# Operand roles in the first modulation matmuls, and how their result reaches M[0] and M[1]

A Trainium2 kernel in Tile, reviewed for correctness before it was run.

## The reference

~~~python
import jax, jax.numpy as jnp
from jax import lax
import numpy as np
D_MODEL = 1024
BATCH = 1
SEQ = 512
DEPTH = 1
GRID_W = 64
CTX_LEN = 256
CONF_WIDTH = D_MODEL
CONF_KERNEL = 31
LRU_WIDTH = 1280
LRU_BLOCKS = 10
LRU_BLOCK_W = LRU_WIDTH // LRU_BLOCKS
LRU_CONV = 4
LRU_PAD = (2, 1)
LRU_C = 8.0
FFN_HIDDEN = 2816
N_MOD = 9
EPS = 1e-6
COL_LRU_X = 2 * CONF_WIDTH
COL_LRU_G = COL_LRU_X + LRU_WIDTH
COL_GATE = COL_LRU_G + LRU_WIDTH
D_IN = COL_GATE + 2 * D_MODEL
kernel_name = "hybrid_conformer_rglru_prefix_block"
def rmsnorm(x, g):
    x32 = x.astype(jnp.float32)
    y = x32 * lax.rsqrt(jnp.mean(x32 * x32, axis=-1, keepdims=True) + EPS)
    return y.astype(x.dtype) * g
def layernorm(x, g, b):
    x32 = x.astype(jnp.float32)
    mu = jnp.mean(x32, axis=-1, keepdims=True)
    xc = x32 - mu
    y = xc * lax.rsqrt(jnp.mean(xc * xc, axis=-1, keepdims=True) + EPS)
    return y.astype(x.dtype) * g + b
def modulate(x, shift, scale):
    return x * (1 + scale) + shift
def depthwise_conv(x, w, b, pad):
    y = lax.conv_general_dilated(x, w[:, None, :], window_strides=(1,), padding=[pad],
                                 dimension_numbers=("NWC", "WIO", "NWC"),
                                 feature_group_count=x.shape[-1])
    return y + b
def swiglu(x, w_up, w_down):
    g, u = jnp.split(x @ w_up, 2, axis=-1)
    return (jax.nn.silu(g) * u) @ w_down
def grid_pos_embedding(seq_len, dim):
    rows = seq_len // GRID_W
    t = jnp.arange(rows * GRID_W)
    row = (t // GRID_W).astype(jnp.float32)
    col = (t % GRID_W).astype(jnp.float32)
    q = dim // 4
    omega = 1.0 / (10000.0 ** (jnp.arange(q, dtype=jnp.float32) / q))
    er = row[:, None] * omega
    ec = col[:, None] * omega
    return jnp.concatenate([jnp.sin(er), jnp.cos(er), jnp.sin(ec), jnp.cos(ec)], axis=-1)
def _combine(left, right):
    a1, b1 = left
    a2, b2 = right
    return a1 * a2, a2 * b1 + b2
def linear_scan(a, b, h0, reverse):
    first = -1 if reverse else 0
    b = b.at[:, first].add(a[:, first] * h0)
    _, h = lax.associative_scan(_combine, (a, b), axis=1, reverse=reverse)
    return h
def rglru_direction(xr, w_a, b_a, w_x, b_x, lam, h0, reverse):
    B, T, _ = xr.shape
    xb = xr.reshape(B, T, LRU_BLOCKS, LRU_BLOCK_W)
    r = jax.nn.sigmoid(jnp.einsum("bthi,hij->bthj", xb, w_a).reshape(B, T, LRU_WIDTH) + b_a)
    ig = jax.nn.sigmoid(jnp.einsum("bthi,hij->bthj", xb, w_x).reshape(B, T, LRU_WIDTH) + b_x)
    log_a = -LRU_C * r.astype(jnp.float32) * jax.nn.softplus(-lam.astype(jnp.float32))
    a = jnp.exp(log_a)
    bb = jnp.sqrt(-jnp.expm1(2.0 * log_a)) * (ig * xr).astype(jnp.float32)
    return linear_scan(a, bb, h0, reverse)
def rglru_scans(u_x, lp, h0f, h0b):
    xr = depthwise_conv(u_x, lp["w_lru_conv"], lp["b_lru_conv"], LRU_PAD)
    hf = rglru_direction(xr, lp["w_rec_gate"][0], lp["b_rec_gate"][0], lp["w_in_gate"][0],
                         lp["b_in_gate"][0], lp["lru_lambda"][0], h0f, False)
    hb = rglru_direction(xr, lp["w_rec_gate"][1], lp["b_rec_gate"][1], lp["w_in_gate"][1],
                         lp["b_in_gate"][1], lp["lru_lambda"][1], h0b, True)
    return xr, hf, hb
def conformer_branch(u_glu, lp):
    v, gt = jnp.split(u_glu, 2, axis=-1)
    u = v * jax.nn.sigmoid(gt)
    u = depthwise_conv(u, lp["w_dw"], lp["b_dw"], (CONF_KERNEL // 2, CONF_KERNEL // 2))
    u = jax.nn.silu(layernorm(u, lp["g_ln"], lp["b_ln"]))
    return u @ lp["w_conf_out"]
def mixer(h, lp, h0f, h0b):
    proj = h @ lp["w_in"] + lp["b_in"]
    y_conf = conformer_branch(proj[..., :COL_LRU_X], lp)
    xr, hf, hb = rglru_scans(proj[..., COL_LRU_X:COL_LRU_G], lp, h0f, h0b)
    y_lru = ((hf + hb).astype(xr.dtype) * jax.nn.gelu(proj[..., COL_LRU_G:COL_GATE])) @ lp["w_lru_out"]
    g_conf, g_lru = jnp.split(jax.nn.sigmoid(proj[..., COL_GATE:]), 2, axis=-1)
    y = (g_conf * y_conf + g_lru * y_lru) @ lp["w_out"]
    return y, hf[:, -1], hb[:, 0]
def context_lru_states(hc, lp):
    u_x = hc @ lp["w_in"][:, COL_LRU_X:COL_LRU_G] + lp["b_in"][COL_LRU_X:COL_LRU_G]
    h0 = jnp.zeros((hc.shape[0], LRU_WIDTH), jnp.float32)
    _, hf, hb = rglru_scans(u_x, lp, h0, h0)
    return hf[:, -1], hb[:, 0]
def layer(x, xc, c, c_ctx, lp, update_context):
    m = jnp.split((jax.nn.silu(c) @ lp["w_mod"] + lp["b_mod"])[:, None, :], N_MOD, axis=-1)
    mc = jnp.split((jax.nn.silu(c_ctx) @ lp["w_mod"] + lp["b_mod"])[None, None, :], N_MOD, axis=-1)
    x = x + 0.5 * m[2] * swiglu(modulate(rmsnorm(x, lp["g_n1"]), m[0], m[1]), lp["w_ffn1_up"], lp["w_ffn1_down"])
    xc = xc + 0.5 * mc[2] * swiglu(modulate(rmsnorm(xc, lp["g_n1"]), mc[0], mc[1]), lp["w_ffn1_up"], lp["w_ffn1_down"])
    hc = modulate(rmsnorm(xc, lp["g_n2"]), mc[3], mc[4])
    if update_context:
        h0 = jnp.zeros((hc.shape[0], LRU_WIDTH), jnp.float32)
        yc, hf_c, hb_c = mixer(hc, lp, h0, h0)
        xc = xc + mc[5] * yc
    else:
        hf_c, hb_c = context_lru_states(hc, lp)
    h = modulate(rmsnorm(x, lp["g_n2"]), m[3], m[4])
    y, _, _ = mixer(h, lp, hf_c, hb_c)
    x = x + m[5] * y
    x = x + 0.5 * m[8] * swiglu(modulate(rmsnorm(x, lp["g_n3"]), m[6], m[7]), lp["w_ffn2_up"], lp["w_ffn2_down"])
    if update_context:
        xc = xc + 0.5 * mc[8] * swiglu(modulate(rmsnorm(xc, lp["g_n3"]), mc[6], mc[7]), lp["w_ffn2_up"], lp["w_ffn2_down"])
    return x, xc
def setup_inputs(seed: int = 0) -> dict:
    key = jax.random.key(seed)
    ks = jax.random.split(key, 32)
    L, D, F = DEPTH, D_MODEL, FFN_HIDDEN
    def nrm(k, shape, scale=1.0):
        return scale * jax.random.normal(k, shape, jnp.float32)
    u = jax.random.uniform(ks[23], (L, 2, LRU_WIDTH), jnp.float32, minval=0.9, maxval=0.999)
    a = u ** (1.0 / LRU_C)
    lam = jnp.log(a) - jnp.log1p(-a)
    return {
        "x": nrm(ks[0], (BATCH, SEQ, D)),
        "c": nrm(ks[1], (BATCH, D)),
        "ctx": nrm(ks[2], (BATCH, CTX_LEN, D)),
        "c_ctx": nrm(ks[3], (D,)),
        "w_mod": nrm(ks[4], (L, D, N_MOD * D), 0.5 * D ** -0.5),
        "b_mod": nrm(ks[5], (L, N_MOD * D), 0.02),
        "g_n1": 1.0 + nrm(ks[6], (L, D), 0.1),
        "w_ffn1_up": nrm(ks[7], (L, D, 2 * F), D ** -0.5),
        "w_ffn1_down": nrm(ks[8], (L, F, D), F ** -0.5),
        "g_n2": 1.0 + nrm(ks[9], (L, D), 0.1),
        "w_in": nrm(ks[10], (L, D, D_IN), D ** -0.5),
        "b_in": nrm(ks[11], (L, D_IN), 0.02),
        "w_dw": nrm(ks[12], (L, CONF_KERNEL, CONF_WIDTH), CONF_KERNEL ** -0.5),
        "b_dw": nrm(ks[13], (L, CONF_WIDTH), 0.02),
        "g_ln": 1.0 + nrm(ks[14], (L, CONF_WIDTH), 0.1),
        "b_ln": nrm(ks[15], (L, CONF_WIDTH), 0.02),
        "w_conf_out": nrm(ks[16], (L, CONF_WIDTH, D), CONF_WIDTH ** -0.5),
        "w_lru_conv": nrm(ks[17], (L, LRU_CONV, LRU_WIDTH), LRU_CONV ** -0.5),
        "b_lru_conv": nrm(ks[18], (L, LRU_WIDTH), 0.02),
        "w_rec_gate": nrm(ks[19], (L, 2, LRU_BLOCKS, LRU_BLOCK_W, LRU_BLOCK_W), LRU_BLOCK_W ** -0.5),
        "b_rec_gate": nrm(ks[20], (L, 2, LRU_WIDTH), 0.02),
        "w_in_gate": nrm(ks[21], (L, 2, LRU_BLOCKS, LRU_BLOCK_W, LRU_BLOCK_W), LRU_BLOCK_W ** -0.5),
        "b_in_gate": nrm(ks[22], (L, 2, LRU_WIDTH), 0.02),
        "lru_lambda": lam,
        "w_lru_out": nrm(ks[24], (L, LRU_WIDTH, D), LRU_WIDTH ** -0.5),
        "w_out": nrm(ks[25], (L, D, D), D ** -0.5),
        "g_n3": 1.0 + nrm(ks[26], (L, D), 0.1),
        "w_ffn2_up": nrm(ks[27], (L, D, 2 * F), D ** -0.5),
        "w_ffn2_down": nrm(ks[28], (L, F, D), F ** -0.5),
        "g_final": 1.0 + nrm(ks[29], (D,), 0.1),
    }
def reference(x, c, ctx, c_ctx, w_mod, b_mod, g_n1, w_ffn1_up, w_ffn1_down, g_n2, w_in, b_in,
              w_dw, b_dw, g_ln, b_ln, w_conf_out, w_lru_conv, b_lru_conv, w_rec_gate, b_rec_gate,
              w_in_gate, b_in_gate, lru_lambda, w_lru_out, w_out, g_n3, w_ffn2_up, w_ffn2_down,
              g_final):
    x = x + grid_pos_embedding(x.shape[1], x.shape[2]).astype(x.dtype)[None]
    xc = ctx
    for i in range(DEPTH):
        lp = dict(w_mod=w_mod[i], b_mod=b_mod[i], g_n1=g_n1[i], w_ffn1_up=w_ffn1_up[i],
                  w_ffn1_down=w_ffn1_down[i], g_n2=g_n2[i], w_in=w_in[i], b_in=b_in[i],
                  w_dw=w_dw[i], b_dw=b_dw[i], g_ln=g_ln[i], b_ln=b_ln[i], w_conf_out=w_conf_out[i],
                  w_lru_conv=w_lru_conv[i], b_lru_conv=b_lru_conv[i], w_rec_gate=w_rec_gate[i],
                  b_rec_gate=b_rec_gate[i], w_in_gate=w_in_gate[i], b_in_gate=b_in_gate[i],
                  lru_lambda=lru_lambda[i], w_lru_out=w_lru_out[i], w_out=w_out[i], g_n3=g_n3[i],
                  w_ffn2_up=w_ffn2_up[i], w_ffn2_down=w_ffn2_down[i])
        x, xc = layer(x, xc, c, c_ctx, lp, i < DEPTH - 1)
    y = rmsnorm(x, g_final)
    return y
_drawn_inputs = setup_inputs
def setup_inputs(seed=0):
    import zlib
    import numpy as np
    out = dict(_drawn_inputs(seed))
    spreads = {}
    factors = {'ctx': 14.212,
     'g_n1': 4.24,
     'b_in': 2.744,
     'b_dw': 8.0,
     'g_ln': 6.146,
     'b_ln': 45.988,
     'b_lru_conv': 3.184,
     'b_rec_gate': 64.0,
     'b_in_gate': 27.139,
     'g_n3': 5.088}
    for name, (base, spread) in spreads.items():
        noise = np.random.default_rng([zlib.crc32(name.encode()), seed]).standard_normal(out[name].shape)
        drawn = base * np.exp(spread * noise) if base else spread * noise
        out[name] = __import__('jax').numpy.asarray(drawn.astype(out[name].dtype))
    for name, factor in factors.items():
        out[name] = (out[name] * factor).astype(out[name].dtype)
    return out
~~~

## The kernel before

This version passed the check below.

Parts that the change does not touch are left out, as marked.

~~~python
from contextlib import ExitStack
import numpy as np
import concourse.bass as bass
import concourse.tile as tile
from concourse import mybir
from concourse._compat import with_exitstack
F32 = mybir.dt.float32
F32R = mybir.dt.float32r
BF16 = mybir.dt.bfloat16
AF = mybir.ActivationFunctionType
ALU = mybir.AluOpType
P = 128
D = 1024
KB = D // P
SEQ = 512
CTX = 256
ALL = CTX + SEQ
F = 2816
FB = F // P
GROUPS = {True: (4, 4, 4, 4, 2, 4), False: (6, 6, 6, 4)}
HMAX = {True: 4, False: 6}
KORD = (0, 2, 4, 6, 1, 3, 5, 7)
LRU = 1280
LB = LRU // P
TAPS = 31
PAD = TAPS // 2
LT = 4
EPS = 1e-6
LOW = 5000
LNAT = 3
ORDER = (
    "c0 f0 f1 w0 a0 c1 f2 s0 w1 a1 f3 c2 g0 o0 s1 w2 o1 a2 s2 c3 f4 w3 s3 f5 w4 a4 g1 o2 o3 f6 s4 w5 "
    "a5 f7 c4 s5 g2 o4 w6 o5 a6 f8 s6 c5 w7 s7 w8 g3 a8 f9 s8 o6 o7 g4 c6 w9 s9 o8 o9"
)
LATE = {0: 7}
UB, TC_, TA, T2 = 4, 8, 4, 8
NPE = 8
NB = 2
BUFS = {"ux": 2, "acc": 1, "xr": 3, "xh": 2, "xl": 2, "r": 3, "ig": 3, "a": 3, "ge": 2, "wgh": 1, "wgl": 1}
PET = {7: 5}
SK = 3
DGB = 3
PAT = {6: 0, 7: 3}
RB, WB = 4, 3
GRID_W = 64
UW = 2 + CTX + 4 + SEQ + 1
XO = CTX + 4
VECS = [
    ("c", 16), ("b_mod", 72), ("g1", 8),
    ("g2", 8), ("g3", 8), ("gf", 8), ("b_in", 52), ("b_dw", 8), ("g_ln", 8), ("b_ln", 8),
    ("b_lc", 10), ("w_dw", 8 * TAPS), ("w_lc", LB * LT), ("b_rec", 20), ("b_ig", 20), ("lam", 20),
]
VOFF = {}
_o = 0
for _n, _s in VECS:
    VOFF[_n] = (_o, _s)
    _o += _s
NV = _o
NVA = VOFF["g2"][0]
@with_exitstack
def block_kernel(ctx: ExitStack, tc: tile.TileContext, io):
    nc = tc.nc
    const = ctx.enter_context(tc.tile_pool(name="const", bufs=1))
    wp = ctx.enter_context(tc.tile_pool(name="wp", bufs=3))
    big = ctx.enter_context(tc.tile_pool(name="big", bufs=1))
    dram = ctx.enter_context(tc.tile_pool(name="dram", bufs=1, space=bass.MemoryType.DRAM))
    V, S, T, GP = nc.vector, nc.scalar, nc.tensor, nc.gpsimd
    def f32(ap):
        return ap.bitcast(F32)
    def region(name, side=None):
        st = ExitStack()
        return st, st.enter_context(tc.tile_pool(name=name, bufs=1, side=side, reuse_waits="tile"))
    temps, last = {}, {}
    def tmp(n=ALL, dt=F32):
        return temps["pool"].tile([P, temps["w"]], dt, name="t", tag="t", bufs=temps["bufs"])[:, :n]
    def keep(tag, n=ALL, dt=F32):
        return temps["pool"].tile([P, n], dt, name=tag, tag=tag)
    def set_temps(pool, w, bufs):
        temps.update(pool=pool, w=w, bufs=bufs)
    PS = {}
    def psum_phase(name, pairs, singles):
        if PS:
            PS["stack"].close()
        st = ExitStack()
        pool = st.enter_context(tc.tile_pool(name=name, bufs=1, space=bass.MemoryType.PSUM, reuse_waits="tile"))
        PS.update(stack=st, pool=pool, pairs=pairs, singles=singles)
    def psum():
        return PS["pool"].tile([P, 1024], F32, name="ps", bufs=PS["pairs"])
    def psum_small():
        return PS["pool"].tile([P, 512], F32, name="psm", bufs=PS["singles"])
    def psum_two():
        if PS["singles"]:
            return [psum_small() for _ in range(2)]
        p_ = psum()
        return [p_[:, :512], p_[:, 512:]]
    psum_phase("psA", 0, 8)
    vec = const.tile([P, NV], F32, name="vec")
    nc.sync.dma_start(vec[:, :NVA], io["vec"][:, :NVA])
    def v_(name, a=0, b=None):
        o, s = VOFF[name]
        return vec[:, o + a:o + (s if b is None else b)]
    x = big.tile([P, KB, SEQ], F32, name="x", tag="x")
    X = [x]
    nh = big.tile([P, KB, SEQ], F32R, name="nh")
    nl = big.tile([P, KB, SEQ], F32R, name="nl")
    regN, N = region("regN", "right")
    nhc = N.tile([P, KB, CTX], F32R, name="nhc")
    nlc = N.tile([P, KB, CTX], F32R, name="nlc")
    regQ, Q = region("regQ", "right")
    regA, A = region("regA", "right")
    xc = Q.tile([P, KB, CTX], F32, name="xc")
    pos = A.tile([P, 288], F32, name="pos")
    set_temps(Q, ALL, TA)
    ones = const.tile([P, P], F32, name="ones")
    GP.memset(ones, 1.0)
    epst = const.tile([P, 1], F32, name="epst")
    GP.memset(epst, EPS)
    tiny = const.tile([P, 1], F32, name="tiny")
    GP.memset(tiny, 2.0 ** -100)
    def split(src, hi, lo):
        S.activation(hi, src, AF.Copy)
        V.tensor_tensor(lo, src, f32(hi), op=ALU.subtract)
    def wload(src, n):
        raws = []
        for a in range(0, n, 1024):
            raw = wp.tile([P, 1024], F32, name="raw", bufs=RB)
            m = min(1024, n - a)
            last["load"] = nc.sync.dma_start(raw[:, :m], src[:, a:a + m])
            raws.append(raw)
        return raws
    def wsplit(raws, i, n, kb, into=None):
        if into is None:
            hi = wp.tile([P, 1024], F32R, name="whi", bufs=WB)
            lo = wp.tile([P, 1024], F32R, name="wlo", bufs=WB)
        else:
            hi, lo = into
        with tc.high_priority():
            split(raws[i][:, :n], hi[:, :n], lo[:, :n])
        r = "p (k m) -> p k m"
        return hi[:, :n].rearrange(r, k=kb), lo[:, :n].rearrange(r, k=kb)
    def mm(ps, w, k, movh, movl, first, last, wk=None):
        wk = k if wk is None else wk
        hi, lo = w
        for p_, h in zip(ps, movh):
            T.matmul(p_, hi[:, wk, :], h, start=first, stop=False)
        for p_, l in zip(ps, movl):
            T.matmul(p_, hi[:, wk, :], l, start=False, stop=False)
        for p_, h in zip(ps, movh):
            T.matmul(p_, lo[:, wk, :], h, start=False, stop=last)
    def both(t, k):
        return [t[0][:, k], t[1][:, k]]
    def lat(t, k):
        return [t[1][:, k]]
    nhs, nls = (nhc, nh), (nlc, nl)
    def ps_both(ps):
        return [ps[:, 256:512], ps[:, 512:1024]]
    cs = const.tile([P, KB, 2], F32, name="cs")
    S.activation(cs.rearrange("p k j -> p (k j)"), v_("c"), AF.Silu)
    c32 = A.tile([P, KB, P], F32, name="c32", tag="cb1")
    V.memset(c32, 0.0)
    V.tensor_copy(c32.rearrange("p k (q r) -> p k q r", q=4)[:, :, :, 0:2],
                  cs[:, :, None, :].to_broadcast([P, KB, 4, 2]))
    def mod_first(k):
        ps = psum_small()
        raw = wload(io["wmod01"][k], 2048)
        last["mod"] = last["load"]
        for i in range(KB):
            T.matmul(ps[:, :256], c32[:, i, :], raw[i // 4][:, (i % 4) * 256:(i % 4 + 1) * 256],
                     start=(i == 0), stop=(i == KB - 1))
        tt = A.tile([P, 256], F32, name="tt", bufs=2)
        V.transpose(tt, ps[:, :256])
        tv = tt.rearrange("p (B q r) -> p B q r", B=2, q=4)
        for q in range(4):
            r = slice(32 * q, 32 * q + 32)
            for B in range(2):
                V.tensor_tensor(M[B][r, k, :], tv[r, B, q, 0:2],
                                v_("b_mod", B * KB + k, B * KB + k + 1)[r].to_broadcast([32, 2]), op=ALU.add)
    def mod_tile(i):
        return const.tile([P, KB, 2], F32, name=f"m{i}")
    M, G = {}, {}
    M[0], M[1] = mod_tile(0), mod_tile(1)
    G1 = const.tile([P, KB, 2], F32, name="G1")
    cb = [A.tile([P, D], F32, name="cb0")]
    def load_cb():
        cb.append(A.tile([P, D], F32, name="cb1", tag="cb1"))
        for j in range(2):
            with tc.issue_after(last["mod"].ins):
                nc.sync.dma_start(cb[j], io["cc"][j:j + 1].to_broadcast([P, D]))
            with tc.issue_after(last["exp"].ins):
                S.activation(cb[j], cb[j], AF.Silu)
    def mod_block(block, out, js):
        raw = wload(io["wmod"][block], 1024)[0]
        for j in js:
            o = A.tile([P, D], BF16, name="junk") if j else raw
            V.scalar_tensor_tensor(o, raw, 1.0, cb[j], op0=ALU.mult, op1=ALU.mult, accum_out=out[:, j:j + 1])
    def mod_steps(i):
        M[i] = mod_tile(i)
        js = (1, 0) if i < 5 else (0,)
        for k in range(KB):
            mod_block(2 * (KB - NPE) + (i - 2) * KB + k, M[i][:, k], js)
            if k == KB - 1:
                bm = v_("b_mod", i * KB, i * KB + KB)[:, :, None].to_broadcast([P, KB, len(js)])
                m = M[i][:, :, :len(js)]
                V.tensor_tensor(m, m, bm, op=ALU.add)
                if i == 2:
                    V.tensor_copy(vec[:, NVA:NVA + 1], m[:, 0, :1])
                    nc.sync.dma_start(vec[:, NVA:], io["vec"][:, NVA:])
                if i in (2, 5, 8):
                    V.tensor_scalar(m, m, 0.5, None, op0=ALU.mult)
                if i in (4, 7):
                    G[i] = scale_of("g2" if i == 4 else "g3", i, n=len(js))
            yield
    mods = (None for i in range(2, 9) for _ in mod_steps(i))
    def more_mods(n=1):
        for _ in range(n):
            next(mods, None)
    def scale_of(name, i, a=0, b=KB, out=None, n=2):
        g = out if out is not None else const.tile([P, KB, 2], F32, name=f"G{i}")
        gv = v_(name, a, b)[:, :, None].to_broadcast([P, b - a, n])
        V.scalar_tensor_tensor(g[:, a:b, :n], M[i][:, a:b, :n], 1.0, gv, op0=ALU.add, op1=ALU.mult)
        return g
    class Squares:
        def __init__(self, tag, w, fast=False):
            self.acc, self.w, self.fast = keep(tag, w), w, fast
        def add(self, src, b):
            if b == 0:
                return S.activation(self.acc, src, AF.Square)
            self.last = tmp(self.w)
            sq = S.activation(self.last, src, AF.Square)
            if b < KB - 1 or not self.fast:
                V.tensor_tensor(self.acc, self.acc, self.last, op=ALU.add)
            return sq
        def total(self, ps):
            T.matmul(ps, ones, self.acc, start=True, stop=not self.fast)
            if self.fast:
                T.matmul(ps, ones, self.last, start=False, stop=True)
    def squares_pair():
        return Squares("acc", SEQ), Squares("accc", CTX)
    def sq_both(sq, b):
        sq[0].add(x[:, b], b)
        return sq[1].add(xc[:, b], b)
    def rstd(sq, tag):
        ps = psum()[:, 512:] if PS["pairs"] else psum_small()
        sq.total(ps[:, :sq.w])
        return rstd_of(ps[:, :sq.w], sq.w, tag)
    LNEXP = "natural_log_exp_and_others"
    def rstd_of(ps, w, tag="rs"):
        vv, y = tmp(w), keep(tag, w)
        S.activation(y, ps, AF.Ln, scale=1.0 / D, bias=epst)
        last["exp"] = S.activation(y, y, AF.Exp, scale=-0.5)
        V.tensor_scalar(vv, ps, 1.0 / D, EPS, op0=ALU.mult, op1=ALU.add)
        q = tmp(w)
        S.activation(q, y, AF.Square, scale=0.5 ** 0.5)
        V.tensor_tensor(q, q, vv, op=ALU.mult)
        V.scalar_tensor_tensor(y, q, 1.5, y, op0=ALU.subtract, op1=ALU.mult, reverse0=True)
        return y
    def mod_split(xs, rs, g, s, k, col, hi, lo):
        n = tmp(xs.shape[-1])
        sh = s[:, k, col:col + 1]
        V.scalar_tensor_tensor(n, xs, g[:, k, col:col + 1], rs, op0=ALU.mult, op1=ALU.mult)
        S.activation(hi, n, AF.Identity, bias=sh)
        V.scalar_tensor_tensor(lo, n, sh, f32(hi), op0=ALU.add, op1=ALU.subtract)
    def norm_lat(k, rs, g, s, c=slice(0, SEQ)):
        mod_split(X[0][:, k, c], rs, g, s, k, 0, nh[:, k, c], nl[:, k, c])
    def norm_ctx(k, rs, g, s):
        mod_split(xc[:, k], rs, g, s, k, 1, nhc[:, k], nlc[:, k])
    class Operands:
        def __init__(self, nw):
            self.nw, self.free, self.parts = nw, [], {}
        def place(self, regions, **tags):
            self.free += [[r, 0] for r in regions]
            for tag, n in tags.items():
                for k in range(4):
                    self.parts[tag, k] = [self.take(n * self.nw) for _ in range(2)]
        def take(self, n):
            f = next(f for f in self.free if f[1] + n <= f[0].shape[-1])
            f[1] += n
            return f[0][:, f[1] - n:f[1]]
        def put(self, tag, k, src, half=None):
            hi, lo = self.parts[tag, k]
            if half is not None:
                c = slice(half * self.nw, (half + 1) * self.nw)
                hi, lo = hi[:, c], lo[:, c]
            split(src, hi, lo)
        def sums(self, k, b11, b12, b21, b22):
            nw = self.nw
            ta, tb = tmp(2 * nw), tmp(2 * nw)
            sub = ALU.subtract
            V.tensor_tensor(tb[:, :nw], b11, b12, op=sub)
            V.tensor_tensor(ta[:, nw:], b12, b22, op=sub)
            V.tensor_tensor(ta[:, :nw], b11, ta[:, nw:], op=sub)
            V.tensor_tensor(tb[:, nw:], b21, ta[:, :nw], op=sub)
            self.put("ta", k, ta)
            self.put("tb", k, tb)
        WHERE = {1: ("b1", 0), 2: ("b2", 0), 3: ("b2", 1), 4: ("tb", 1), 5: ("tb", 0), 6: ("ta", 0), 7: ("ta", 1)}
        def of(self, p, k):
            tag, half = self.WHERE[p]
            c = slice(half * self.nw, (half + 1) * self.nw)
            hi, lo = self.parts[tag, k]
            return hi[:, c], lo[:, c]
    class UpWeights:
        def __init__(self, reg, src):
            self.pool, self.src = reg, src
            self.raw, self.at = None, {}
        def load(self):
            if self.raw is None:
                self.raw = wload(self.src, 2048)
        def a(self):
            self.load()
            w = self.pair(self.raw[0])
            self.at.update({1: (w, 0), 2: (w, 4)})
        def b(self):
            r0, r1 = self.raw
            add = ALU.add
            s = self.pool[0].tile([P, 1024], F32, name="s21")
            self.s4 = self.pool[0].tile([P, 512], F32, name="s4")
            V.tensor_tensor(s[:, 512:], r1[:, :512], r1[:, 512:], op=add)
            V.tensor_tensor(s[:, :512], s[:, 512:], r0[:, :512], op=add)
            w = self.pair(s)
            self.at.update({6: (w, 0), 5: (w, 4)})
            V.tensor_tensor(self.s4, s[:, :512], r0[:, 512:], op=add)
            V.tensor_tensor(r1[:, :512], r1[:, :512], r0[:, :512], op=add)
        def c(self):
            w = self.pair(self.raw[1])
            self.at.update({7: (w, 0), 4: (w, 4)})
        def d(self):
            into = [self.pool[0].tile([P, 512], F32R, name=f"w4{t}") for t in "hl"]
            split(self.s4, *into)
            self.at[3] = ([t.rearrange("p (k m) -> p k m", k=4) for t in into], 0)
        def pair(self, src):
            into = [wp.tile([P, 1024], F32R, name=t, bufs=WB) for t in ("whi", "wlo")]
            split(src, *into)
            return [t.rearrange("p (k m) -> p k m", k=8) for t in into]
        def all(self):
            self.a()
            self.b()
            self.c()
            self.d()
    def product(ps, w, p, ops, first):
        (hi, lo), o = w.at[p]
        for k in range(4):
            h, l = ops.of(p, k)
            kw = {} if first else {"skip_group_check": True}
            T.matmul(ps, hi[:, o + k, :], h, start=first and k == 0, stop=False, **kw)
            T.matmul(ps, hi[:, o + k, :], l, start=False, stop=False, **kw)
            T.matmul(ps, lo[:, o + k, :], h, start=False, stop=k == 3, **kw)
    class UpBlock:
        def __init__(self, w, ops):
            self.w, self.ops, self.nw = w, ops, ops.nw
            self.ps, self.v = {}, None
        def mm(self, p, bank):
            first = bank not in self.ps
            if first:
                self.ps[bank] = psum_small()[:, :self.nw]
            product(self.ps[bank], self.w, p, self.ops, first)
        def one(self):
            self.mm(1, 1)
            self.v = tmp(2 * self.nw)
            S.activation(self.v[:, :self.nw], self.ps[1], AF.Copy)
        def two(self):
            self.mm(2, 1)
            self.g = tmp(2 * self.nw)
            S.activation(self.g[:, :self.nw], self.ps[1], AF.Silu)
        def rest(self, steps, begun):
            nw, ps = self.nw, self.ps
            sub = ALU.subtract
            if not begun:
                self.one()
            v = self.v
            self.mm(5, 3)
            S.activation(v[:, nw:], ps[3], AF.Copy)
            self.mm(6, 2)
            if begun:
                g = self.g
            else:
                g = self.g = tmp(2 * nw)
            V.tensor_tensor(g[:, nw:], ps[2], v[:, :nw], op=sub)
# ... lines 378 to 395 left out
    def ffn(reg, up, downs, gate, two, ops, begin, parts, between):
# ... lines 397 to 423 left out
        for gi, gs in enumerate(groups):
            hs = reg[0].tile([P, 2 * HMAX[two] * w], F32R, name="H")
# ... lines 426 to 487 left out
    HALVES = slice(0, SEQ // 2), slice(SEQ // 2, SEQ)
# ... lines 489 to 499 left out
    for b in range(KB):
        xv = x[:, b].rearrange("p (r c) -> p r c", c=GRID_W)
        if b < 4:
            t = er[:, b, :, None].to_broadcast([P, 8, GRID_W])
        else:
            t = ec[:, b - 4, None, :].to_broadcast([P, 8, GRID_W])
        V.tensor_tensor(xv, xv, t, op=ALU.add)
        sq = sq_both(acc1, b)
# ... lines 508 to 511 left out
    xr = A.tile([P, KB * ALL], F32, name="xr", tag="H").rearrange("p (k n) -> p k n", k=KB)
# ... lines 513 to 515 left out
    nbx = A.tile([P, 26 * 384], F32R, name="nbx")
# ... lines 517 to 519 left out
    def hook1():
        for k in range(KB):
# ... lines 522 to 524 left out
            b = xr[:, k]
            for j, c in ((1, slice(0, CTX)), (0, slice(CTX, ALL))):
                S.activation(b[:, c], b[:, c], AF.Identity, scale=G1[:, k, j:j + 1], bias=M[0][:, k, j:j + 1])
            if k % 2 == 0:
                ops1.put("b1", k // 2, b[:, :ALL // 2])
            else:
                ops1.put("b2", k // 2, b)
                ops1.sums(k // 2, *(xr[:, q, c] for q in (k - 1, k) for c in (slice(0, ALL // 2), slice(ALL // 2, ALL))))
        load_cb()
    def done_lat():
# ... lines 535 to 542 left out
    saved = dram.tile([P, KB, SEQ], F32, name="saved")
    acc2 = squares_pair()
    ffn([A], io["up1"], [io[f"down1_{g}"] for g in range(len(GROUPS[True]))], 2, True, ops1, hook1,
        [(slice(CTX, ALL), lambda d: x[:, d], 0, acc2[0], done_lat),
         (slice(0, CTX), lambda d: xc[:, d], 1, acc2[1], done_ctx)], lambda n=1: more_mods(n))
    psum_phase("psB", 3, 2)
    lam = v_("lam")
    la = A.tile([P, 6, 20], F32, name="la")
    e, s_, s2, q, sp, rc = (la[:, i] for i in range(6))
    sp24 = const.tile([P, 2, 20], F32, name="sp24")
# ... lines 553 to 567 left out
    bh = const.tile([P, 92], F32, name="bh")
    V.tensor_scalar(bh[:, :52], v_("b_in"), 0.5, None, op0=ALU.mult)
    V.tensor_scalar(bh[:, 52:], vec[:, VOFF["b_rec"][0]:VOFF["b_rec"][0] + 40], 0.5, None, op0=ALU.mult)
    hb_in, hb_v, hb_g, hb_rec, hb_ig = (bh[:, a:b] for a, b in ((0, 52), (0, 8), (8, 16), (52, 72), (72, 92)))
# ... lines 572 to 574 left out
    def blocks(pool, tag, bufs, dt=F32R, n=1):
        return [pool.tile([P, SEQ], dt, name=f"{tag}{i}", tag=tag, bufs=bufs) for i in range(n)]
    cv = big.tile([P, KB, SEQ], F32, name="cv", tag="x")
    B = regB = None
    def work(tag, n=ALL, dt=F32):
        return B.tile([P, n], dt, name=tag, tag=tag, bufs=BUFS[tag])
    b_in = v_("b_in")
    wdw = v_("w_dw").rearrange("p (b k) -> p b k", b=KB)
    wlc = v_("w_lc").rearrange("p (b k) -> p b k", b=LB)
    b_dw, b_lc, b_rec, b_ig = v_("b_dw"), v_("b_lc"), v_("b_rec"), v_("b_ig")
    def after_first():
        nonlocal B, regB
# ... lines 587 to 589 left out
    def conv_block(j, hook=None):
        raw = wload(io["wvg"][j], 2048)
        p_ = psum_two()
        wts = [(i, wsplit(raw, i, 1024, KB)) for i in range(2)]
        order = [(k, t) for k in range(KB) for t in wts] if j == 0 else [(k, t) for t in wts[::-1] for k in range(KB)]
        for k, (i, wt) in order:
# ... lines 596 to 598 left out
        u = Y.tile([P, SEQ + 2 * PAD], F32, name="u", tag="u", bufs=UB)
# ... lines 600 to 602 left out
        sg = Y.tile([P, SEQ], F32, name="sg", bufs=2)
# ... lines 604 to 607 left out
    def conv_taps(j, u):
        o = cv[:, j, :]
        n_pe = PET.get(j, 0)
        if n_pe:
            pc = psum_small()
            for t in range(n_pe):
                dg = C.tile([P, P], F32, name="dg", bufs=DGB)
# ... lines 615 to 657 left out
    def lru_scan(b, gated):
        R, I, A_ = zip(*gated)
# ... lines 660 to 682 left out
    def lru_gate(i):
        raw = wload(io["wlg"][i], 2048)
        p_ = psum_two()
        for j in range(2):
            wt = wsplit(raw, j, 1024, KB)
            for k in range(KB):
                mm([p_[j]], wt, k, [nh[:, k]], [nl[:, k]], k == 0, k == KB - 1)
# ... lines 690 to 729 left out
    yh = C.tile([P, LB, SEQ], F32R, name="yh", tag="yh")
    set_temps(C, SEQ, TC_)
    ident = C.tile([P, P], F32, name="ident")
# ... lines 733 to 790 left out
    uh = C.tile([P, KB, SEQ], F32R, name="uh", tag="yh")
    ul = blocks(Y, "y", LB + 1, n=KB)
    uhb = [uh[:, j] for j in range(KB)]
    g_ln, b_ln = v_("g_ln"), v_("b_ln")
    for j in range(KB):
        n = tmp(SEQ)
# ... lines 797 to 799 left out
    X[0] = x = big.tile([P, KB, SEQ], F32, name="x2", tag="x")
# ... lines 801 to 812 left out
    HW = SEQ // 2
    b0 = E.tile([P, KB, HW], F32, name="b0")
# ... lines 815 to 839 left out
    acc4 = []
    gf = v_("gf")
    regD = [None]
    reg2 = []
    def hook2():
# ... lines 845 to 848 left out
        ops2.place([DD.tile([P, 24 * HW], F32R, name="nb2")], ta=2, tb=2)
# ... lines 850 to 883 left out
def _layout(i):
# ... lines 885 to 888 left out
    parts = {
        "c": np.stack([_cols(i["c"][0]), _cols(i["c_ctx"])], -1).reshape(P, -1),
        "b_mod": _cols(i["b_mod"][0]), "g1": _cols(i["g_n1"][0]),
        "g2": _cols(i["g_n2"][0]), "g3": _cols(i["g_n3"][0]), "gf": _cols(i["g_final"]),
        "b_in": _cols(i["b_in"][0]), "b_dw": _cols(i["b_dw"][0]), "g_ln": _cols(i["g_ln"][0]),
# ... lines 894 to 925 left out
def kernel(**inputs):
# ... lines 927 to 930 left out
    io = {k: nc.dram_tensor(f"in_{k}", v.shape, F32, kind="ExternalInput").ap() for k, v in arrays.items()}
    io["out"] = nc.dram_tensor("out_y", (KB, P, SEQ), F32, kind="ExternalOutput").ap()
# ... lines 933 to 938 left out
~~~

## The change

The first two modulation vectors are computed with the weight block as the stationary operand and the two-column `cs` as the moving operand. The product then lands with the output feature on the partition, which is the layout that M[0] and M[1] need. This removes the padded `c32` tile, the 32x32 vector transpose and the eight per-quadrant bias adds. One `tensor_scalar` per vector now adds the bias on the way out of PSUM.

~~~diff
--- before.py
+++ after.py
@@ -155,27 +155,18 @@
     def ps_both(ps):
         return [ps[:, 256:512], ps[:, 512:1024]]
     cs = const.tile([P, KB, 2], F32, name="cs")
     S.activation(cs.rearrange("p k j -> p (k j)"), v_("c"), AF.Silu)
-    c32 = A.tile([P, KB, P], F32, name="c32", tag="cb1")
-    V.memset(c32, 0.0)
-    V.tensor_copy(c32.rearrange("p k (q r) -> p k q r", q=4)[:, :, :, 0:2],
-                  cs[:, :, None, :].to_broadcast([P, KB, 4, 2]))
     def mod_first(k):
         ps = psum_small()
         raw = wload(io["wmod01"][k], 2048)
         last["mod"] = last["load"]
-        for i in range(KB):
-            T.matmul(ps[:, :256], c32[:, i, :], raw[i // 4][:, (i % 4) * 256:(i % 4 + 1) * 256],
-                     start=(i == 0), stop=(i == KB - 1))
-        tt = A.tile([P, 256], F32, name="tt", bufs=2)
-        V.transpose(tt, ps[:, :256])
-        tv = tt.rearrange("p (B q r) -> p B q r", B=2, q=4)
-        for q in range(4):
-            r = slice(32 * q, 32 * q + 32)
-            for B in range(2):
-                V.tensor_tensor(M[B][r, k, :], tv[r, B, q, 0:2],
-                                v_("b_mod", B * KB + k, B * KB + k + 1)[r].to_broadcast([32, 2]), op=ALU.add)
+        for B in range(2):
+            for i in range(KB):
+                o = (i % 4) * 256 + B * P
+                T.matmul(ps[:, 2 * B:2 * B + 2], raw[i // 4][:, o:o + P], cs[:, i, :], start=(i == 0), stop=(i == KB - 1))
+        for B in range(2):
+            V.tensor_scalar(M[B][:, k, :], ps[:, 2 * B:2 * B + 2], v_("b_mod", B * KB + k, B * KB + k + 1), None, op0=ALU.add)
     def mod_tile(i):
         return const.tile([P, KB, 2], F32, name=f"m{i}")
     M, G = {}, {}
     M[0], M[1] = mod_tile(0), mod_tile(1)
~~~

## The check

The check is the build for the chip, then a run in the instruction-level simulator with its race detector on. The run must end, and the outputs must be finite and agree with the reference within bounds. The ways it can end:

A. it passes
B. a data race: two accesses to the same memory (SBUF, PSUM or DRAM) that nothing orders, a PSUM bank conflict among them
C. a semaphore race: a wait that different increments can meet, or an increment or clear that is not ordered with a wait and can change what the wait sees
D. deadlock or hang: instructions wait on each other for ever, whether the build finds the cycle, the simulator stops, or the run times out
E. NaN or inf turns up in an output or on the way
F. wrong values: finite, but they differ from the reference by more than the check allows
G. a read of memory that was never written or still holds another tile's data, or an access out of bounds
H. the build refuses the kernel: no space, an operand or instruction that the hardware rules do not allow, or a check of the builder such as low-precision accumulation
I. the chip stops the program with an error

## The review, before the run

**Least trusted place: two groups in one bank.** `ps` is one single, [P, 512] F32, exactly one bank. Group B=0 writes columns 0:2 and group B=1 writes columns 2:4, and each has its own `start=(i == 0)`. The PSUM page of the Trainium skill says a start clears the written bits of the whole bank but leaves the data. That would be fatal if the groups interleaved, because the next B=0 matmul would overwrite its partial sum. The loop has B outside and i inside, so all eight B=0 matmuls, stop included, precede the B=1 start in program order. Columns 0:2 only lose bits, and nothing accumulates there again.

**Could the scheduler interleave them?** B=0 at i=4 needs `raw[1]`, while B=1 at i=0 needs only `raw[0]`, so the second group's start may have its data first. Tile orders any same-bank pair within one tensor, disjoint columns included. The B=1 start therefore stays behind B=0 at i=7.

**PSUM read against write.** Both `V.tensor_scalar` reads are traced after all 16 matmuls. The same bank rule makes the B=0 read wait for the last B=1 matmul, so VectorE does not read the bank while TensorE writes it. Other k use other singles of the eight in `psum_phase("psA", 0, 8)`, and slot reuse waits for both reads.

**Layout.**
- The matmul gives `out[m, j] = sum_p raw[p, o + m] * cs[p, i, j]`.
- The old moving slice was `(i % 4) * 256` wide 256, with B as its upper half. The new `o = (i % 4) * 256 + B * P` picks the same 128 columns. Its maximum is 768 + 128 + 128 = 1024, the end of the tile.
- The old transpose delivered `M[B][32q + a]` from column `B*128 + 32q + a`, so m = 32q + a matches.
- Column j is c then c_ctx, as `np.stack([...], -1)` builds it and as `G1[:, k, j:j + 1]` and `M[0][:, k, j:j + 1]` read it.

**Shapes and dtypes.** Stationary is [128, 128] F32, moving is [128, 2] F32 and output is [128, 2] F32 at byte 0 or 8 of the bank. Full F32 operands were already used here, so precision is unchanged in kind, and the order of i is the same. The bias is a [P, 1] F32 scalar and the only tensor input is in PSUM. No VectorE instruction here has two SBUF tensor inputs.

**Uninitialised reads.** Only columns 0:4 of `ps` are read, and all four are written on 128 partitions. `cs` is filled completely by the Silu activation (16 values). `b_mod` lies at offsets 16 to 88, inside the first load `vec[:, :NVA]` with NVA = 96.

**Slots of `raw`.** `raw[0]` is now held until B=1 at i=3, after B=0 has used `raw[1]`; before, it was free after i=3. One call needs two of RB=4 slots at once. A stall would need three slots held by work that waits on this modulation. The other early loads visible come in pairs (`wload(self.src, 2048)`), and the single loads of `mod_block` need `cb`, filled after this step. No cycle found.

**The `cb1` tag.** `c32` was its first tenant, with the same 1024 F32. Now `load_cb` is the only user; it fills [P, D] by broadcast DMA before the Silu. `last["mod"]` is still set in `mod_first`. Dropping `c32` and `tt` only shrinks region A's needs.

**M tiles.** Each k writes `M[B][:, k, :]` on all partitions; the later reads by `scale_of` and the Identity activation are ordinary tracked dependencies.

Chances: A 92%, B 1.5%, C 0.5%, D 1.5%, E 0.5%, F 2%, G 0.5%, H 1.2%, I 0.3%.

Forecast: A

## The result

The version passed the check. It also gave the right result on a Trainium2 chip.

## Which parts matter

Each of these was run through the same check:

- the change without its part at lines 159 to 162 (from `c32 = A.tile([P, KB, P], F32, name="c32", tag="cb1")`) of the kernel before: passed the check

## Why

**Two accumulation groups share a bank.** `ps = psum_small()` is [P, 512] F32, which is one full bank. Group B=0 owns columns 0:2 and group B=1 owns columns 2:4, each opened by `start=(i == 0)`. By the Trainium skill's PSUM page, a start clears the written bits of the whole bank in the quadrants it touches, and leaves the data.

Here that does no harm, because `for B in range(2):` stands outside `for i in range(KB):`. All eight B=0 matmuls are issued before the B=1 start. Columns 0:2 then lose their bits, but nothing adds to them afterwards, and their data stay.

A small slip would have broken it: exchanging the two loops (not run). At i=0 both groups would start, and B=1's start would clear B=0's bits. B=0 at i=1 would then overwrite instead of adding. By that rule M[0] would lose the i=0 term of its sum, finite and wrong, unless a group check like the one that `skip_group_check` in `product` turns off stopped the run first. M[1] would be right, since no start follows its own.

**Order on the engines.** The B=1 start needs only `raw[0]`, while B=0 at i=4 needs `raw[1]`, so a free scheduler would have a motive to move it forward. Accesses to one bank of one tensor are kept in order, disjoint columns included. The same ordering holds the first `V.tensor_scalar` read back until the last B=1 matmul.

**Indices.** The old product took `(i % 4) * 256` with width 256, and output column B*128 + m was feature m of block k of vector B. The new `o = (i % 4) * 256 + B * P` slices the same 128 columns as stationary operand, so feature m comes out on partition m. The old transpose put column B*128 + 32q + a on partition 32q + a, which is the same place. The largest end is 768 + 128 + 128 = 1024, the width of a `raw` tile. Leaving `B * P` out would have given M[1] the product of M[0] (not run).

**Initialised reads.** The two adds read columns 0:4 of `ps`, and the matmuls write those on all 128 partitions. `cs` is filled by one Silu activation. `b_mod` occupies columns 16 to 88 of `vec`, inside the first load of NVA = 96 columns.

**The bias.** `v_("b_mod", B * KB + k, B * KB + k + 1)` is one column, one value per partition, so the add serves both conditioning columns over 128 partitions. It needs no quadrant split.

**Removal of `c32`.** The run with the part at lines 159 to 162 left out of the change also passed. The deletion of `c32`, its memset and its copy is therefore not what makes the new version right. With or without that earlier tenant of `cb1`, `load_cb` gets its tile.

**What is not settled.** No run isolates the loop order, the slice or the bias add, so those rest on reading the code. The longer hold on `raw[0]` did not deadlock this build. That any other arrangement of loads would also be safe with RB = 4 is not shown.

## On a chip

A simulator pass by itself leaves open whether PSUM on the chip treats the two starts in one bank as the model does. Here the result shown says the version also gave the right result on a Trainium2 chip, and the PSUM skill page's measured rule that a start clears bits and not data agrees with that. Nothing shown speaks about its speed there.

## The review in hindsight

The forecast was right, and the deciding step was the first one: "The loop has B outside and i inside, so all eight B=0 matmuls, stop included, precede the B=1 start in program order." It named the real hazard, two starts in one bank, and closed it with the loop nest. It then asked whether the scheduler could undo that order and closed this with same-bank ordering.

The layout step followed the old 32x32 transpose to its destination, partition 32q + a, and compared it with the new output row. That shows that each feature keeps its partition.

The remark that dropping `c32` and `tt` "only shrinks region A's needs" fits the run that kept `c32` and passed, though `c32` itself saves no space, because `load_cb` still needs the `cb1` slot of the same size. The `raw` slot step ended at "No cycle found", a weaker kind of closure than the others; the passing build bears it out for this arrangement only.

## What to carry to other kernels

When two accumulation groups are put in disjoint columns of one PSUM bank, check that one group is finished before the other's start is issued; by the PSUM skill page a start clears the bits of the whole bank in the quadrants written and leaves the data. When stationary and moving operands are exchanged, follow one output element through the old layout steps and through the new index, and compare the partition and column where it lands.
